# A change to a kernel

A Trainium2 kernel in Tile. Each change is traced through the code before it is run; then its result is given, and at the end why.

## The inputs

From the reference program:

~~~python
D_MODEL = 1024
BATCH = 1
SEQ = 256
DEPTH = 2
CHUNK = 64
N_META = 16
CONV_WIDTH = 31
POOL_WINDOWS = (2, 4, 8, 16)
N_POOL_GROUPS = len(POOL_WINDOWS)
POOL_GROUP = D_MODEL // N_POOL_GROUPS
D_FF = 2816
N_EXPERTS = 8
TOP_K = 2
D_FF_EXPERT = 3584
N_MIX_A = (DEPTH + 1) // 2
N_MIX_B = DEPTH // 2
N_DENSE = (DEPTH + 1) // 2
N_MOE = DEPTH // 2
RMS_EPS = 1e-6
LN_EPS = 1e-5
DEPTH_2 = 1
HEAD_DIM = 64
NSA_HEADS = 8
NSA_KV_GROUPS = 2
NSA_HPG = NSA_HEADS // NSA_KV_GROUPS
NSA_WIDTH = NSA_HEADS * HEAD_DIM
NSA_KV_WIDTH = NSA_KV_GROUPS * HEAD_DIM
CMP_LEN = 32
CMP_STRIDE = 16
CMP_HIDDEN = 2 * HEAD_DIM
SLC_BLOCK = 64
SLC_TOPN = 16
WINDOW = 512
MOBA_HEADS = 8
MOBA_WIDTH = MOBA_HEADS * HEAD_DIM
MOBA_BLOCK = 256
MOBA_TOPK = 3
TOTAL_HEADS = NSA_HEADS + MOBA_HEADS
Q_CHUNK = 32
COL_WIDTHS = (NSA_WIDTH, 6 * NSA_KV_WIDTH, 3 * NSA_HEADS, NSA_WIDTH, 3 * MOBA_WIDTH, MOBA_WIDTH, 2 * D_MODEL)
DEPTH_3 = 1
LRU_W = 256
LRU_BLOCKS = 4
LRU_BLOCK_W = LRU_W // LRU_BLOCKS
def setup_inputs(seed=0):
    out = dict(first_inputs(seed))
    for name, value in second_inputs(seed + 1).items():
        if name != "x":
            out[name + "_2"] = value
    for name, value in third_inputs(seed + 2).items():
        if name != "x":
            out[name + "_3"] = value
    return out
def setup_inputs(seed=0):
    import zlib
    import numpy as np
    out = dict(_drawn_inputs(seed))
    spreads = {}
    factors = {'cmp_pe_k_2': 8.0,
     'norm_mix_g_3': 5.151,
     'lru_ba_3': 26.22,
     'lru_bx_3': 8.0,
     'mlstm_ig_b_3': 64.0,
     'norm_ffn_g_3': 5.549,
     'final_norm_g_3': 7.673}
    for name, (base, spread) in spreads.items():
        noise = np.random.default_rng([zlib.crc32(name.encode()), seed]).standard_normal(out[name].shape)
        drawn = base * np.exp(spread * noise) if base else spread * noise
        out[name] = __import__('jax').numpy.asarray(drawn.astype(out[name].dtype))
    for name, factor in factors.items():
        out[name] = (out[name] * factor).astype(out[name].dtype)
    return out
~~~

## The kernel

This version passes the check below. Parts that the changes do not touch are left out, as marked.

~~~python
# ... lines 1 to 3 stand in the diff
import concourse.tile as tile
from concourse import mybir
F32 = mybir.dt.float32
F32R = mybir.dt.float32r
I32 = mybir.dt.int32
AF = mybir.ActivationFunctionType
OP = mybir.AluOpType
AX = mybir.AxisListType
PSUM = bass.MemoryType.PSUM
P = 128
D = 1024
KC = D // P
SEQ = 256
NMETA = 16
T0 = SEQ + NMETA
TAPS = 31
FF = 2816
NE = 8
FE = 3584
HD = 64
# ... lines 24 to 29 stand in the diff
class Kit:
    def __init__(self, ctx, tc):
        self.tc, self.nc = tc, tc.nc
        self.rows, self.pre, self.done, self.pieces, self.wide, self.turn = {}, {}, {}, 2, True, 0
        self.const = ctx.enter_context(tc.tile_pool(name="const", bufs=1, reuse_waits="tile"))
        self.bufs, self.order, self.nth = {"raw": 5, "big": 5}, ("raw",), 0
        self.rawp = ctx.enter_context(tc.tile_pool(name="rawp", bufs=1))
        self.hip = ctx.enter_context(tc.tile_pool(name="hip", bufs=3))
        self.lop = ctx.enter_context(tc.tile_pool(name="lop", bufs=2))
        self.ps = ctx.enter_context(tc.tile_pool(name="ps", bufs=1, space=PSUM))
        nc = self.nc
        jp = self.const.tile([P, P], F32, name="jp")
        nc.gpsimd.iota(jp, pattern=[[1, P]], base=0, channel_multiplier=-1,
                       allow_small_or_imprecise_dtypes=True)
        self.ident = self.const.tile([P, P], F32, name="ident")
        nc.vector.tensor_scalar(self.ident, jp, 0.0, None, op0=OP.is_equal)
        self.identr = self.const.tile([P, P], F32R, name="identr")
        nc.vector.tensor_copy(self.identr, self.ident)
        self.upper = self.const.tile([P, P], F32R, name="upper")
        nc.vector.tensor_scalar(self.upper, jp, 0.0, None, op0=OP.is_gt)
        self.jp = jp
        self.slots = self.const.tile([P, 2 * P], F32, name="slots")
        nc.gpsimd.iota(self.slots, pattern=[[1, 2 * P]], base=0, channel_multiplier=0,
# ... lines 53 to 63 left out
    def mm_tile(self, shape, name="mm"):
        self.turn = 1 - self.turn if self.wide else 0
        return self.ps.tile(shape, F32, tag=("mm", "sc")[self.turn], name=name, bufs=2)
    def sc_tile(self, shape, name="sc"):
        return self.ps.tile(shape, F32, tag="sc", name=name, bufs=2)
    def acc_tile(self, shape, name="acc"):
        return self.ps.tile(shape, F32, tag="acc", name=name, bufs=2)
    def tp_tile(self, shape, dt=F32, name="tp"):
        return self.ps.tile(shape, dt, tag="tp", name=name, bufs=2)
    def stream(self, parts, key=None, turn=False):
        if key in self.done:
            return self.done.pop(key)
        raw = self.pre.pop(key, None) if key is not None else None
        return self.parts_of(self.load(parts) if raw is None else raw, turn)
    def load(self, parts):
# ... lines 79 to 85 left out
        raw = self.raw_tile([P, a, n], self.order[self.nth % len(self.order)])
        self.nth += 1
        at = 0
        for v in parts:
            if parts[0].shape[1] == KC:
                nc.sync.dma_start(raw[:, :, at:at + v.shape[2]], v)
                at += v.shape[2]
# ... lines 93 to 99 left out
    def parts_of(self, raw, turn=False):
        nc = self.nc
        _, a, n = raw.shape
        hi = self.hip.tile([P, a, n], F32R, tag="whi", name="whi")
        lo = self.lop.tile([P, a, n], F32R, tag="wlo", name="wlo")
# ... lines 105 to 118 left out
    def mm3(self, out, lhi, llo, rhi, rlo, start, stop):
        mm = self.nc.tensor.matmul
        mm(out, lhi, rhi, start=start, stop=False)
        mm(out, lhi, rlo, start=False, stop=False)
        mm(out, llo, rhi, start=False, stop=stop)
    def split(self, hi, lo, src):
        self.nc.scalar.copy(hi, src)
        self.nc.vector.tensor_sub(lo, src, f(hi))
    def row_bcast(self, pool, vec, name):
        t = pool.tile([P, D], F32, name=name)
        self.nc.gpsimd.dma_start(t, bass.AP(tensor=vec.tensor, offset=vec.offset,
                                            ap=[[0, P], [1, D]]))
        return t
    def load_rows(self, queue, groups, vr):
        at = 0
        for _, ap in groups:
            for r0 in range(0, ap.shape[0], 16):
                r1 = min(r0 + 16, ap.shape[0])
                queue.dma_start(vr[at + r0:at + r1, 0:ap.shape[1]], ap[r0:r1])
            at += ap.shape[0]
    def load_vectors(self, name, queue, groups, vr, heat=0):
# ... lines 140 to 142 left out
        at = 0
        if any(ap.shape[1] < D for _, ap in groups):
            nc.vector.memset(vr[0:R], 0.0)
        for names, ap in groups:
            for k, n in enumerate(names):
                self.rows[n] = vec, at + k
            at += ap.shape[0]
        if queue:
            self.load_rows(queue, groups, vr)
        tp = self.tp_tile([P, KC, 64])
        if heat:
            self.heated = self.heat(self.onesr[:, None, :].to_broadcast([P, 4, P]), heat,
                                    tp.rearrange("p c r -> p (c r)"))
        for c in range(KC):
            nc.tensor.transpose(tp[:, c, 0:R], vr[0:R, c * P:(c + 1) * P], self.ident[0:R, 0:R])
        nc.vector.tensor_copy(vec, tp[:, :, 0:R])
    def v(self, name, c, k=0):
        vec, r = self.rows[name]
        return vec[:, c, r + k:r + k + 1]
    def gain_product(self, name, a, b):
        (va, ra), (vb, rb) = self.rows[a], self.rows[b]
        t = self.const.tile([P, KC, 1], F32, name=name)
        self.nc.vector.tensor_mul(t, va[:, :, ra:ra + 1], vb[:, :, rb:rb + 1])
        self.rows[name] = t, 0
    def add_square(self, pool, ss, x, c, tag="sq", bufs=2, acc=None):
        first = acc is not None and c == 0
        sq = acc if first else pool.tile(list(x.shape), F32, tag=tag, name="sq", bufs=bufs)
        self.nc.scalar.activation(sq, x, AF.Square)
        if acc is None:
# ... lines 172 to 180 left out
    def warm(self, func, after, square=False):
        junk = self.const.tile([1, 2], F32, name="warm", bufs=2)
        src = after[0:1, 0:1]
        if square:
            self.nc.scalar.activation(junk[:, 0:1], src, AF.Square)
            src = junk[:, 0:1]
        self.nc.scalar.activation(junk[:, 1:2], src, func)
    def heat(self, rhs, n, ps=None):
        ps = self.mm_tile([P, 512], name="heat") if ps is None else ps
        for _ in range(n):
            last = self.nc.tensor.matmul(ps, self.identr, rhs, start=True, stop=True)
        return last
# ... lines 193 to 198 stand in the diff
        nc = self.nc
        ss = pool.tile([P, 2], F32, name=name)
        for i in range(2):
            junk = pool.tile([P, D], F32, tag=tag, name="junk")
            nc.scalar.activation(junk, x[:, i, :], AF.Square, accum_out=ss[:, i:i + 1])
        nc.scalar.activation(ss, ss, AF.Sqrt, bias=self.eps[:, 0:1], scale=1.0 / D)
        nc.vector.reciprocal(ss, ss)
        return ss
    def row_norm_turn(self, pool, hi, lo, x, gain, tmp=None):
# ... lines 208 to 212 left out
        for c in range(KC):
            tp = self.tp_tile([P, 2 * P])
            for i in range(2):
                nc.tensor.transpose(tp[:, i * P:(i + 1) * P], xn[:, i, c * P:(c + 1) * P], self.ident)
            nc.scalar.activation(hi[:, c, :], tp, AF.Copy, scale=self.v(gain, c))
            nc.vector.scalar_tensor_tensor(lo[:, c, :], tp, self.v(gain, c), f(hi[:, c, :]),
                                           op0=OP.mult, op1=OP.subtract)
    def token_row(self, pool, s, name):
        d = pool.tile([P, 2, P], F32, tag="m", name="diag", bufs=2)
        for i in range(2):
            self.nc.vector.tensor_scalar(d[:, i, :], self.ident, s[:, i:i + 1], None, op0=OP.mult)
        ps = self.tp_tile([P, 2, P])
        self.nc.tensor.matmul(ps, self.ones, d, start=True, stop=True)
# ... lines 226 to 228 left out
    def gain_turn(self, hi, lo, x, gain):
        for c in range(KC):
            tp = self.tp_tile([P, 2 * P])
            for i in range(2):
                self.nc.tensor.transpose(tp[:, i * P:(i + 1) * P], x[:, i, c * P:(c + 1) * P], self.ident)
            self.gain_split(hi[:, c, :], lo[:, c, :], tp, gain, c)
    def proj_cols(self, w, hi, lo, n, evac, width=P, tile=None):
        whi, wlo = w
        for j in range(whi.shape[2] // width):
            ps = (tile or self.mm_tile)([P, n])
            s = slice(j * width, (j + 1) * width)
            for k in range(KC):
                self.mm3(ps[0:width], whi[:, k, s], wlo[:, k, s], hi[:, k, :], lo[:, k, :],
                         k == 0, k == KC - 1)
            evac(j, ps)
    def proj_rows(self, ws, hi, lo, evac):
        n = ws[0][0].shape[2]
        ps = [self.mm_tile([P, n], name=f"pr{i}") for i in range(2)]
        done = 0
        for whi, wlo in ws:
            for i in range(2):
                ts = slice(i * P, (i + 1) * P)
                for k in range(whi.shape[1]):
                    kk = done + k
                    self.mm3(ps[i], hi[:, kk, ts], lo[:, kk, ts], whi[:, k, :], wlo[:, k, :],
                             kk == 0, kk == KC - 1)
            done += whi.shape[1]
        for i in range(2):
            evac(i, ps[i])
    def turn_split(self, hi, lo, src, n):
        for c in range(n):
            tp = self.tp_tile([P, 2 * P])
# ... lines 261 to 263 left out
    def out_rows(self, w, hi, lo, nk, evac):
        ps = [[(self.mm_tile if i else self.acc_tile)([P, 512], name=f"po{i}{h}") for h in range(2)]
              for i in range(2)]
        for k0 in range(0, nk, 2):
            whi, wlo = self.stream(w[:, k0:k0 + 2, :])
            last = k0 + 2 == nk
            for i, h, k in (((i, h, k) for i in range(2) for h in range(2) for k in range(2)) if last else
                            ((i, h, k) for k in range(2) for i in range(2) for h in range(2))):
                ts, ns = slice(i * P, (i + 1) * P), slice(h * 512, (h + 1) * 512)
# ... lines 273 to 276 left out
def view(w):
    return w.rearrange("(k p) n -> p k n", p=P)
def first_dense(K, I, xT, r1, mixed):
    tc, nc = K.tc, K.nc
    with ExitStack() as s0:
# ... lines 282 to 319 left out
        with tc.tile_pool(name="conv", bufs=1, reuse_waits="tile") as cv:
            conformer(K, I, cv, uhi, ulo, r)
        r = main.tile([P, T0], F32, name="r2")
        with tc.tile_pool(name="ffn0", bufs=1, reuse_waits="tile") as fp:
# ... lines 324 to 352 left out
            own = [fp.tile([P, NF - KC, T0], F32R, name=f"h{n}") for n in ("hi", "lo")]
            hhi, hlo = ([o[:, k, :] for k in range(NF - KC)] + [u[:, k, :] for k in range(KC)]
                        for o, u in zip(own, (uhi, ulo)))
            WG, WU = view(I["ffn_w_gate"][0]), view(I["ffn_w_up"][0])
            gate_up_cols(K, fp, lambda t: WG[:, :, t * 256:(t + 1) * 256],
                         lambda t: WU[:, :, t * 256:(t + 1) * 256], vhi, vlo, r, hhi, hlo, T0)
            WD = view(I["ffn_w_down"][0])
            ss = K.tp_tile([P, T0], name="ss3")
            pw = [K.raw_tile([P, KC, 256], name=f"pw{n}", dt=F32R) for n in "hl"]
            K.split(*pw, K.load(I["pool_w_group"][0].rearrange("g (k p) n -> p (g k) n", p=P)))
            for t in range(4):
                pd = [K.acc_tile([P, T0], name=f"pd{j}") for j in range(2)]
                for k0 in range(0, NF, 8):
                    nk = min(8, NF - k0)
                    whi, wlo = K.stream(WD[:, k0:k0 + nk, t * 256:(t + 1) * 256])
# ... lines 368 to 378 left out
                xh, xl = (fp.tile([P, 2, T0], F32R, name=f"x{n}", bufs=2) for n in "hl")
# ... lines 380 to 390 left out
def conformer(K, I, cv, uhi, ulo, r):
# ... lines 392 to 403 left out
    def conv_tensor(c, taps=TAPS, between={}):
        pc = K.acc_tile([P, T0])
# ... lines 406 to 419 left out
    for t in range(4):
# ... lines 421 to 423 left out
        def ev_g(j, ps):
            sg = cv.tile([P, T0], F32, name="sg", bufs=2)
# ... lines 426 to 447 left out
    for c in half[2:]:
        pc = conv_tensor(c)
# ... lines 450 to 454 left out
    ps = K.mm_tile([P, T0])
    for i in half:
        nc.tensor.matmul(ps, K.mean_w, y[:, i, :], start=i == half[0], stop=i == half[-1])
    nc.scalar.activation(m0, ps, AF.Copy, scale=2.0)
    ss = K.tp_tile([P, T0], name="ssy")
    def about_mean(c, *args):
        pc = conv_tensor(c, *args)
# ... lines 462 to 477 left out
    about_mean(7, TAPS, {PC: lambda: [K.add_square(cv, ss, y[:, i, :], i, tag="sg") for i in half],
                         3 * PC: lambda: [add(c) for c in (4, 2, 3)]})
    add(7)
    K.heat(K.onesr[:, None, :].to_broadcast([P, 4, P]), 34)
# ... lines 482 to 487 left out
    K.warm(AF.Silu, var)
    rs = cv.tile([P, T0], F32, tag="up", name="rs", bufs=8)
    for c in range(KC):
        nc.vector.tensor_sub(y[:, c, :], y[:, c, :], dm)
    nc.vector.reciprocal(rs, var)
    for c in range(KC):
        nc.vector.tensor_mul(y[:, c, :], y[:, c, :], rs)
        nc.scalar.activation(y[:, c, :], y[:, c, :], AF.Silu, bias=K.v("ln_b", c), scale=K.v("ln_g", c))
        K.split(uhi[:, c, :], ulo[:, c, :], y[:, c, :])
def gate_up_cols(K, pool, wg_of, wu_of, uhi, ulo, r, hhi, hlo, n):
    nc = K.nc
    for t in range(FF // 256):
        wg = K.stream(wg_of(t))
        wu = K.stream(wu_of(t))
        sg = {}
        def ev_g(j, ps):
            s = pool.tile([P, n], F32, name="sgl", bufs=2)
            if r is None:
                nc.scalar.activation(s, ps, AF.Silu)
            else:
                nc.vector.tensor_mul(s, ps, r)
                nc.scalar.activation(s, s, AF.Silu)
            sg[j] = s
        def ev_u(j, ps):
            h = pool.tile([P, n], F32, name="hid", bufs=2)
            nc.vector.tensor_mul(h, ps, sg[j])
            if r is not None:
                nc.vector.tensor_mul(h, h, r)
            K.split(hhi[2 * t + j], hlo[2 * t + j], h)
        K.proj_cols(wg, uhi, ulo, n, ev_g)
        K.proj_cols(wu, uhi, ulo, n, ev_u)
def first_pool(K, xT, mixed, r):
    tc, nc = K.tc, K.nc
    with tc.tile_pool(name="pool", bufs=1, reuse_waits="tile") as pp:
        z = pp.tile([P, KC, NMETA + T0], F32, name="z")
        nc.gpsimd.memset(z[:, :, 0:NMETA], 0.0)
        for g in (0, 1, 3, 2):
            cs = slice(2 * g, 2 * g + 2)
            (nc.gpsimd if g == 3 else nc.vector).tensor_mul(z[:, cs, NMETA:], mixed[:, cs, :],
                                                            r[:, None, :].to_broadcast([P, 2, T0]))
            if g:
                nc.gpsimd.tensor_sub(xT[:, cs, NMETA:], xT[:, cs, NMETA:], z[:, cs, 2 * NMETA:])
        for g in range(4):
            cs, w = slice(2 * g, 2 * g + 2), 2 << g
            win = pp.tile([P, 2, T0], F32, name="win", bufs=2)
            if g == 0:
                nc.vector.tensor_sub(win, z[:, cs, NMETA - 1:NMETA + T0 - 1], z[:, cs, NMETA:])
            else:
                for j in range(2):
                    nc.vector.tensor_tensor_scan(win[:, j, :], z[:, 2 * g + j, NMETA:],
                                                 z[:, 2 * g + j, NMETA - w:NMETA + T0 - w], 0.0,
# ... lines 539 to 544 stand in the diff
        tc, nc = K.tc, K.nc
        self.comb = pool.tile([P, 2, NE], F32, name="comb")
        self.slot = pool.tile([P, 2, NE], F32, name="slot")
        self.rms = pool.tile([P, 2], F32, name="rms")
        self.sq = pool.tile([P, 2, 2], F32, name="sq")
        self.e = pool.tile([P, 2, 3], F32, name="e")
        self.t = pool.tile([P, 2, NE], F32, name="tc")
        self.over = pool.tile([1, 1], I32, name="over")
# ... lines 553 to 558 stand in the diff
            pl = K.mm_tile([NE, SEQ])
            def logits(c0, c1):
                for c in range(c0, c1):
                    nc.tensor.matmul(pl, wr[:, c, :], h3T[:, c, :], start=c == 0, stop=c == KC - 1)
            def turned(h, i, ps):
                ns = slice(h * 512, (h + 1) * 512)
                for q in range(4):
                    nc.tensor.transpose(ps[:, q * P:(q + 1) * P], h3T[:, 4 * h + q, i * P:(i + 1) * P], K.ident)
                nc.scalar.copy(self.xhi[:, i, ns], ps)
                nc.scalar.copy(row[:, i, ns], ps)
                nc.gpsimd.tensor_sub(self.xlo[:, i, ns], row[:, i, ns], f(self.xhi[:, i, ns]))
            logits(0, 4)
            turned(0, 0, K.tp_tile([P, 512]))
            logits(4, 6)
            turned(0, 1, K.tp_tile([P, 512]))
            logits(6, 8)
            LT = tmp.tile([NE, SEQ], F32, name="LT")
            nc.vector.tensor_copy(LT, pl)
            L = K.mm_tile([P, 2, NE])
            for i in range(2):
                nc.tensor.transpose(L[:, i, :], LT[:, i * P:(i + 1) * P], K.ident[0:NE, 0:NE])
            for i in range(2):
                turned(1, i, K.acc_tile([P, 512]))
            K.heat(self.xhi[:, 1, 0:512], HEAT2)
            self.choose(tmp, L, i8)
            for i in range(2):
                for h in range(2):
                    junk = tmp.tile([P, 512], F32, name="junk", bufs=2)
                    nc.scalar.activation(junk, row[:, i, h * 512:(h + 1) * 512], AF.Square,
                                         accum_out=self.sq[:, i, h:h + 1])
    def choose(self, tmp, L, i8):
        K = self.K
        nc = K.nc
        m = self.pool.tile([P, 2, 2], F32, name="m")
        ix = tmp.tile([P, 2, 2], F32, name="ix")
        oh = [self.pool.tile([P, 2, NE], F32, name=f"oh{k}") for k in range(2)]
        L2 = tmp.tile([P, 2, NE], F32, name="L2")
        t = tmp.tile([P, 2, NE], F32, name="t")
        cur = L
        for k in range(2):
            nc.vector.tensor_reduce(m[:, k, :], cur, axis=AX.X, op=OP.max)
            mb = m[:, k, :][:, :, None].to_broadcast([P, 2, NE])
            nc.vector.tensor_tensor(t, cur, mb, op=OP.is_lt)
            nc.vector.scalar_tensor_tensor(t, t, float(2 * NE), i8, op0=OP.mult, op1=OP.add)
            nc.vector.tensor_reduce(ix[:, k, :], t, axis=AX.X, op=OP.min)
            nc.vector.tensor_tensor(oh[k], i8, ix[:, k, :][:, :, None].to_broadcast([P, 2, NE]),
                                    op=OP.is_equal)
            if k == 0:
                nc.vector.scalar_tensor_tensor(L2, oh[0], -3e38, L, op0=OP.mult, op1=OP.add)
                cur = L2
        M = self.pool.tile([P, 2, NE], F32R, name="M")
        nc.vector.tensor_add(M, oh[0], oh[1])
        pp = K.mm_tile([P, 2, NE])
        nc.tensor.matmul(pp, K.upper, M, start=True, stop=False)
        nc.tensor.matmul(pp[:, 1, :], K.onesr, M[:, 0, :], start=False, stop=True)
# ... lines 614 to 625 stand in the diff
        nc.vector.tensor_add(self.rms, self.sq[:, :, 0], self.sq[:, :, 1])
        nc.scalar.activation(self.rms, self.rms, AF.Sqrt, bias=K.eps[:, 0:1], scale=1.0 / D)
        nc.vector.reciprocal(self.rms, self.rms)
        nc.vector.tensor_sub(e[:, :, 0], m[:, 1, :], m[:, 0, :])
        nc.vector.tensor_mul(e[:, :, 0], e[:, :, 0], self.rms)
        nc.scalar.activation(e[:, :, 0], e[:, :, 0], AF.Exp)
        nc.vector.tensor_scalar(e[:, :, 2], e[:, :, 0], 1.0, None, op0=OP.add)
        nc.vector.reciprocal(e[:, :, 1], e[:, :, 2])
        nc.vector.tensor_mul(e[:, :, 2], e[:, :, 0], e[:, :, 1])
# ... lines 635 to 652 stand in the diff
            for src in (self.xhi, self.xlo):
# ... lines 654 to 661 stand in the diff
                    self.combine()
            rp = K.tp_tile([P, 2])
            for j in range(2):
                for i in range(2):
# ... lines 666 to 680 stand in the diff
                n = 2048 // w
                for name, W in (("g", WG), ("u", WU)):
                    for k0 in range(0, KC, n):
                        yield (e, name, b, k0), W[:, k0:k0 + n, at:at + w]
            if b:
# ... lines 686 to 702 stand in the diff
                return
            n = views[key].shape[1] // 2
            for k in (0, n):
                part = views[key][:, k:k + n, :]
                raw = K.raw_tile([P, n, part.shape[2]], "more")
                parts = K.raw_tile([P, 2, n, part.shape[2]], "more", name="parts", dt=F32R)
                hi, lo = parts[:, 0], parts[:, 1]
                nc.sync.dma_start(raw, part)
                nc.scalar.copy(hi, raw)
                nc.vector.tensor_sub(lo, raw, f(hi))
                yield k, n, hi, lo
        def run_down(d):
            for b, hh, hl in d:
                for q0 in range(0, 4, 2):
                    for q, h, w in ((at + i, h, (whi[:, i], wlo[:, i])) for at, n, whi, wlo in tile_of("d", b + q0)
                                    for i in range(n) for h in range(2)):
# ... lines 719 to 725 stand in the diff
            for n in "gu":
                ps = pgu[n] = [K.mm_tile([P, 512]) for _ in halves]
                for k0 in range(0, KC, 2048 // width):
                    for k, hi, lo in ((k0 + at + i, whi[:, i, :], wlo[:, i, :])
# ... lines 730 to 741 stand in the diff
            K.pieces = 1
            if b == len(BLOCKS) - 1:
                then()
            if down is not None:
# ... lines 746 to 751 stand in the diff
                hh = pool.tile([P, 512], F32R, name="mhh", bufs=2)
                hl = pool.tile([P, 512], F32R, name="mhl", bufs=2)
                K.split(hh, hl, tp)
                down.append((start // P + 4 * h, hh, hl))
        run_down(down)
        for h in range(2):
            ns = slice(h * 512, (h + 1) * 512)
            yh = pool.tile([P, 512], F32R, tag="mhh", name="yh", bufs=2)
            yl = pool.tile([P, 512], F32R, tag="mhl", name="yl", bufs=2)
            K.split(yh, yl, py[h])
# ... lines 762 to 777 stand in the diff
    nc.scalar.dma_start(wr, view(I["moe_w_router"][0]))
    for c in range(KC):
        nc.gpsimd.tensor_scalar(wr[:, c, :], wr[:, c, :], K.v("ffn1", c), None, op0=OP.mult)
    i8 = pool.tile([P, 2, NE], F32, name="i8")
    nc.gpsimd.iota(i8, pattern=[[0, 2], [1, NE]], base=0, channel_multiplier=0,
                   allow_small_or_imprecise_dtypes=True)
    return wr, i8
def first_moe(K, I, h3T, row, router, routed, ahead, cap=P):
    tc, nc = K.tc, K.nc
    with ExitStack() as s0:
        pool = s0.enter_context(tc.tile_pool(name="moe", bufs=1, reuse_waits="tile"))
        K.more, K.bufs["more"] = s0.enter_context(tc.tile_pool(name="more", bufs=1, reuse_waits="tile")), 2
        moe = Moe(K, I, pool, h3T, row, *router, K.slots)
        routed()
        K.order, K.nth = TURNS, 0
        with tc.tile_pool(name="moe_a", bufs=1, reuse_waits="tile") as work:
            for n, (key, part) in enumerate(islice(moe.tiles(0), TURNS.index("more"))):
# ... lines 795 to 805 stand in the diff
def second_loads(I):
    W = view(I["w_in_2"][0])
    return [[W[:, :, 0:128], W[:, :, 256:384]], [W[:, :, 128:256], W[:, :, 384:512]],
            W[:, :, 512:768], [W[:, :, 768:896], W[:, :, 1024:1152]]]
def second_block(K, I, x, rows):
    tc, nc = K.tc, K.nc
    W = view(I["w_in_2"][0])
    sl = slopes()
    with ExitStack() as s0:
        b2 = s0.enter_context(tc.tile_pool(name="b2", bufs=1, reuse_waits="tile"))
        uhi = K.raw_tile([P, KC, SEQ], name="uhi", dt=F32R)
        ulo = K.raw_tile([P, KC, SEQ], name="ulo", dt=F32R)
        first = second_loads(I)
        w = K.stream(first[0], "b20", turn=True)
        K.gain_turn(uhi, ulo, x, "fpre2")
        st = b2.tile([P, 2, 2], F32, name="st")
        g = K.rows["gfin_row"]
# ... lines 823 to 825 left out
        for n, t in enumerate((x, xg)):
            for i in range(2):
                junk = b2.tile([P, D], F32, tag="vr", name="junk")
                nc.scalar.activation(junk, t[:, i, :], AF.Square, scale=D ** -0.5, accum_out=st[:, n, i:i + 1])
        nc.vector.tensor_scalar(st[:, 0], st[:, 0], 1e-6, None, op0=OP.add)
        nc.vector.scalar_tensor_tensor(st[:, 1], st[:, 0], 1e-6, st[:, 1], op0=OP.mult, op1=OP.add)
        nc.scalar.activation(st, st, AF.Sqrt)
        known = nc.vector.reciprocal(st, st)
        s = st[:, 1]
# ... lines 835 to 837 left out
        def cols(c0, out, scale, n=2):
            K.proj_cols(K.stream(W[:, :, c0:c0 + n * P]), uhi, ulo, SEQ,
                        lambda j, ps: nc.vector.tensor_mul(out(j), ps, scale))
        qa = b2.tile([P, 4, SEQ], F32, tag="qa", name="qa")
        for t in range(2):
            if t:
                with tc.issue_after(known.ins):
                    w = K.stream(first[1], "b21", turn=True)
            K.proj_cols(w, uhi, ulo, SEQ, lambda j, ps: nc.vector.tensor_mul(qa[:, 2 * t + j, :], ps, sb8))
        kv = b2.tile([P, 2, SEQ], F32, tag="kb", name="kv")
        with tc.issue_after(known.ins):
            w = K.stream(first[2], "b22", turn=True)
# ... lines 850 to 853 left out
        K.proj_cols(K.stream(first[3], "b23"), uhi, ulo, SEQ,
                    lambda j, ps: nc.vector.tensor_mul(kT[:, j, :], ps, sb))
        for i in range(2):
            nc.vector.tensor_scalar(x[:, i, :], xg[:, i, :], st[:, 0, i:i + 1], None, op0=OP.mult)
        dm = b2.tile([P, 3 * P], F32, name="dm")
        nc.gpsimd.iota(dm[:, P:], pattern=[[-1, SEQ]], base=P, channel_multiplier=1,
                       allow_small_or_imprecise_dtypes=True)
        nc.gpsimd.affine_select(out=dm[:, P:], in_=dm[:, P:], pattern=[[-1, SEQ]], base=P,
# ... lines 862 to 869 left out
        K.wide = False
# ... lines 871 to 928 left out
        ys.append([b2.tile([P, 4, SEQ], F32R, tag=t, name=f"yb{t}") for t in ("qa", "vr")])
# ... lines 930 to 935 left out
        sg = [K.raw_tile([P, 8, SEQ], name=f"sg{b}") for b in range(2)]
# ... lines 937 to 943 left out
        for b, n in enumerate(("w_branch_a_2", "w_branch_b_2")):
            for t in range(2):
                whi, wlo = K.stream(view(I[n][0])[:, :, t * 512:(t + 1) * 512])
# ... lines 947 to 958 left out
        K.wide = True
        g = K.row_bcast(rows, I["norm_post_2"][0], "g")
        K.warm(AF.Sqrt, sg[1][:, 0, :], square=True)
        rs = b2.tile([P, 2, 3], F32, name="rso")
        r = b2.tile([P, 2, D], F32, tag="y0", name="r")
        def ev_out(i, h, ps):
            ns = slice(h * 512, (h + 1) * 512)
# ... lines 966 to 968 left out
            if h:
# ... lines 970 to 972 left out
                for h in range(2):
                    ns = slice(h * 512, (h + 1) * 512)
# ... lines 975 to 977 left out
def rows_of(K, W, c0, uhi, ulo, evac, n=512):
    step = 2048 // n
    K.proj_rows([K.stream(W[:, k:k + step, c0:c0 + n]) for k in range(0, KC, step)], uhi, ulo, evac)
def compress(K, I, b2, kv, kc, vblk):
# ... lines 982 to 985 left out
    for b, n in enumerate("kv"):
        src = I[f"cmp_w1_{n}_2"][0].rearrange("l d e -> d l e")
# ... lines 988 to 993 left out
    tp = K.tp_tile([P, 32])
# ... lines 995 to 998 left out
    for b in range(2):
        bs = slice(b * HD, (b + 1) * HD)
        for g in range(2):
            kg = kv[bs, g, :]
            src = bass.AP(tensor=kg.tensor, offset=kg.offset, ap=[list(kg.ap[0]), [1, 32], [16, 15]])
# ... lines 1004 to 1015 left out
    tp = K.tp_tile([P, 2, 2, 16])
# ... lines 1017 to 1019 left out
    hv = b2.tile([P, 4, 2, 16], F32, name="hv")
# ... lines 1021 to 1030 left out
    nc.gpsimd.iota(own, pattern=[[16, 2], [32, 4], [1, 16]], base=0, channel_multiplier=-1,
                   allow_small_or_imprecise_dtypes=True)
# ... lines 1033 to 1040 left out
    nc.gpsimd.iota(dist, pattern=[[P, 2], [-16, 15]], base=-31, channel_multiplier=1,
                   allow_small_or_imprecise_dtypes=True)
# ... lines 1043 to 1046 left out
    p = b2.tile([P, 2, 4, 2, 16], F32, name="pc")
# ... lines 1048 to 1059 left out
    nc.vector.tensor_reduce(m, pv, axis=AX.X, op=OP.max)
# ... lines 1061 to 1065 left out
    nc.vector.tensor_reduce(m, pv, axis=AX.X, op=OP.add)
# ... lines 1067 to 1073 left out
    tp = K.tp_tile([P, 2, P])
# ... lines 1075 to 1077 left out
def attend(K, b2, dm, po, sl, qk, v, gate, start, stop):
# ... lines 1079 to 1084 left out
        ps = K.sc_tile([P, 3 * P])
# ... lines 1086 to 1088 left out
    tiles = (slice(0, P), slice(P, 3 * P))
# ... lines 1090 to 1101 left out
        tp = K.tp_tile([P, 3 * P])
# ... lines 1103 to 1117 left out
def third_mix(K, I, x):
    tc, nc = K.tc, K.nc
    W = view(I["w_in_3"][0])
    with ExitStack() as s0:
# ... lines 1122 to 1132 left out
        def cols(c0, out, scale, n=256, width=P, w=None):
            K.proj_cols(w or K.stream(W[:, :, c0:c0 + n]), uhi, ulo, SEQ,
                        lambda j, ps: nc.vector.tensor_mul(out(j), ps[0:width], scale[0:width]), width)
# ... lines 1136 to 1161 left out
        K.wide = False
# ... lines 1163 to 1172 left out
        ys = [[b3.tile([P, 2, SEQ], F32R, name=f"y{n}{b}") for n in "hl"] for b in range(3)]
# ... lines 1174 to 1184 left out
        rows_of(K, W, 2056, uhi, ulo, ev_sv, n=256)
# ... lines 1186 to 1192 left out
        sg = [K.raw_tile([P, 8, SEQ], name=f"sg{b}") for b in range(3)]
# ... lines 1194 to 1200 left out
        for b in (1, 2, 0):
            whi, wlo = K.stream(view(I[("w_out_lru_3", "w_out_mlstm_3", "w_out_sb_3")[b]][0]))
# ... lines 1203 to 1214 left out
        K.wide = True
        K.warm(AF.Sqrt, sg[0][:, 0, :], square=True)
        K.out_rows(view(I["w_o_3"][0]), mhi, mlo, KC, lambda i, h, ps: add_half(nc, x, i, h, ps, 0.5))
def add_half(nc, x, i, h, ps, scale):
    ns = slice(h * 512, (h + 1) * 512)
# ... lines 1220 to 1259 left out
        ps = K.sc_tile([P, 2, 2 * P])
# ... lines 1261 to 1263 left out
        ps = K.sc_tile([P, 2, P])
# ... lines 1265 to 1272 left out
def mlstm(K, I, pool, causal, qk, gio, mv, mo, y):
# ... lines 1274 to 1280 left out
    nc.vector.tensor_scalar(upto, K.jp, 0.0, None, op0=OP.is_ge)
    tp = K.tp_tile([P, 2, 8])
# ... lines 1283 to 1298 left out
    tp = K.tp_tile([4, SEQ])
# ... lines 1300 to 1305 left out
    tp = K.tp_tile([P, 2, 4])
# ... lines 1307 to 1326 left out
        ps = K.sc_tile([P, 3 * P])
# ... lines 1328 to 1334 left out
    for i in range(2):
# ... lines 1336 to 1341 left out
        hv = hb[:, i, :].rearrange("p (h d) -> p h d", h=4)
# ... lines 1343 to 1388 left out
def third_ffn(K, I, x, out, rows):
    tc, nc = K.tc, K.nc
    with tc.tile_pool(name="ffn3", bufs=1, reuse_waits="tile") as fp:
# ... lines 1392 to 1406 left out
        def ev(i, h, ps):
            add_half(nc, x, i, h, ps, 1.0)
            ns = slice(h * 512, (h + 1) * 512)
# ... lines 1410 to 1425 left out
def body(tc, I, out):
    nc = tc.nc
    with ExitStack() as ctx:
        K = Kit(ctx, tc)
        cols = ctx.enter_context(ExitStack())
        cp = cols.enter_context(tc.tile_pool(name="cols", bufs=1, side="right"))
# ... lines 1432 to 1435 left out
        cp = cols.enter_context(tc.tile_pool(name="cols2", bufs=1, side="right", reuse_waits="tile"))
        router = router_weights(K, I, cp)
        first_pool(K, xT, mixed, r1)
        rows = ctx.enter_context(tc.tile_pool(name="rows", bufs=1, reuse_waits="tile"))
        row = rows.tile([P, 2, D], F32, name="row")
        def ahead():
            K.order = ("raw",)
            K.rows["gfin_row"] = K.row_bcast(rows, I["final_norm_g"], "g")
            for k, parts in enumerate(second_loads(I)):
                K.pre[f"b2{k}"] = K.load(parts)
# ... lines 1446 to 1464 left out
    arrays, I = {}, {}
# ... lines 1466 to 1468 left out
        I[name] = nc.dram_tensor(f"in_{name}_dram", a.shape, mybir.dt.from_np(a.dtype),
                                 kind="ExternalInput").ap()
# ... lines 1471 to 1475 left out
~~~

## The check

Each version is built for the chip and then run in the instruction-level simulator with its race detector on. The run must end, and the outputs must be finite and agree with the reference within bounds. A version can fail by a data race, a semaphore race, a deadlock, NaN or inf, wrong values, a read of memory that it has not written, or a refusal by the build. The simulator fills memory that was never written with NaN and refuses most reads of bytes that still belong to an earlier tile. Tile gives a tile its slot at its first write; tiles of one tag take their slots in the order in which the code first writes them, while other ready work may be reordered; a deadlock over slots is found when the kernel is built.

## Change 1, to the kernel above

~~~diff
--- before.py
+++ after.py
@@ -1,3 +1,4 @@
+from collections import namedtuple
 from contextlib import ExitStack
 from itertools import islice
 import concourse.bass as bass
@@ -24,6 +25,7 @@
 BIG = 1e30
 TURNS = ("raw", "big") * 5 + ("more",) * 2
 BLOCKS = ((0, 1024), (1024, 1024), (2048, 1024), (3072, 512))
+HALF, FEW = 64, 3
 HEAT0, HEAT1, HEAT2 = 10, 34, 8
 def f(x):
     return x.bitcast(F32)
@@ -193,6 +195,8 @@
     def gain_split(self, hi, lo, src, gain, c):
         g = self.v(gain, c)
         inst = self.nc.scalar.activation(hi, src, AF.Copy, scale=g)
+        if lo is None:
+            return inst
         self.nc.vector.scalar_tensor_tensor(lo, src, g, f(hi), op0=OP.mult, op1=OP.subtract)
         return inst
     def row_rstd(self, pool, x, name="rr", tag="junk"):
@@ -539,6 +543,7 @@
                                                  op0=OP.add, op1=OP.subtract)
             nc.vector.scalar_tensor_tensor(xT[:, cs, NMETA:], win[:, :, NMETA:], 1.0 / w, xT[:, cs, NMETA:],
                                            op0=OP.mult, op1=OP.add)
+Expert = namedtuple("Expert", "few number key slot comb")
 class Moe:
     def __init__(self, K, I, pool, h3T, row, wr, i8, slots):
         self.K, self.I, self.pool, self.row = K, I, pool, row
@@ -553,6 +558,14 @@
         self.xhi = pool.tile([P, 2, D], F32R, name="xhi")
         self.xlo = pool.tile([P, 2, D], F32R, name="xlo")
         self.iota = slots
+        self.iota2 = K.jp
+        for y in range(2):
+            nc.vector.tensor_copy(self.iota2[:, y * HALF:(y + 1) * HALF], slots[:, 0:HALF])
+        self.cnt = pool.tile([P, NE], F32, name="cnt")
+        self.past = pool.tile([P, 2, NE], F32, name="past")
+        self.rank = pool.tile([P, NE - 1, NE - 1], F32, name="rank")
+        self.by_rank = {n: pool.tile([P, 2, NE - 1], F32, name=f"{n}r") for n in ("slot", "comb")}
+        self.order = pool.tile([1, NE - 1], I32, name="order")
         with ExitStack() as s:
             tmp = s.enter_context(tc.tile_pool(name="route", bufs=1, reuse_waits="tile"))
             K.heat(K.onesr[:, None, :].to_broadcast([P, 4, P]), HEAT1)
@@ -614,12 +627,41 @@
         nc.vector.tensor_scalar(t, f(M), 1.0, -4.0 * SEQ, op0=OP.subtract, op1=OP.mult)
         nc.vector.tensor_add(self.slot, pp[:, 0:2, :], t)
         self.m, self.oh = m, oh
-        mx = tmp.tile([P, 1], F32, name="mx")
         pc = K.tp_tile([P, NE])
         for i in range(2):
             nc.tensor.matmul(pc, K.onesr, M[:, i, :], start=i == 0, stop=i == 1)
-        nc.vector.tensor_reduce(mx, pc, axis=AX.X, op=OP.max)
-        nc.vector.tensor_copy(self.over, mx[0:1, :])
+        nc.vector.tensor_copy(self.cnt, pc)
+        self.i8 = i8
+    def sort(self):
+        nc, N = self.K.nc, NE - 1
+        t = self.pool.tile([P, N, N], F32, name="sort")
+        u = self.pool.tile([P, NE], F32, name="sortu")
+        v = self.pool.tile([P, NE], F32, name="sortv")
+        i8 = self.i8[:, 0, :]
+        rows = lambda x: x[:, :, None].to_broadcast([P, N, N])
+        cols = lambda x: x[:, None, :].to_broadcast([P, N, N])
+        nc.vector.scalar_tensor_tensor(u, self.cnt, float(NE), i8, op0=OP.mult, op1=OP.subtract)
+        nc.vector.tensor_tensor(t, cols(u[:, 1:NE]), rows(u[:, 1:NE]), op=OP.is_lt)
+        nc.vector.memset(v[:, 0:1], float(N))
+        nc.vector.tensor_reduce(v[:, 1:NE], t, axis=AX.X, op=OP.add)
+        nc.vector.tensor_tensor(self.rank, cols(v[:, 1:NE]), rows(i8[:, 0:N]), op=OP.is_equal)
+        nc.vector.tensor_tensor(t, self.rank, cols(i8[:, 1:NE]), op=OP.mult)
+        nc.vector.tensor_reduce(u[:, 1:NE], t, axis=AX.X, op=OP.add)
+        nc.vector.tensor_copy(self.order, u[0:1, 1:NE])
+        self.ranked("slot", self.slot)
+        nc.vector.tensor_scalar(v, v, float(FEW) - 0.5, None, op0=OP.is_lt)
+        nc.vector.tensor_scalar(v, v, float(HALF - P), float(P), op0=OP.mult, op1=OP.add)
+        nc.vector.tensor_tensor(self.past, self.slot, v[:, None, :].to_broadcast([P, 2, NE]), op=OP.subtract)
+        nc.vector.tensor_sub(v, self.cnt, v)
+        nc.vector.tensor_reduce(u[:, 0:1], v, axis=AX.X, op=OP.max)
+        nc.vector.tensor_scalar(u[:, 0:1], u[:, 0:1], 0.0, None, op0=OP.max)
+        nc.vector.tensor_copy(self.over, u[0:1, 0:1])
+    def ranked(self, name, src):
+        nc, N = self.K.nc, NE - 1
+        t = self.pool.tile([P, N, N], F32, name="sort")
+        for i in range(2):
+            nc.vector.tensor_tensor(t, self.rank, src[:, i, 1:NE][:, None, :].to_broadcast([P, N, N]), op=OP.mult)
+            nc.vector.tensor_reduce(self.by_rank[name][:, i, :], t, axis=AX.X, op=OP.add)
     def combine(self):
         K, nc, m, oh = self.K, self.K.nc, self.m, self.oh
         e, t = self.e, self.t
@@ -635,18 +677,20 @@
         nc.vector.tensor_mul(self.comb, oh[0], e[:, :, 1][:, :, None].to_broadcast([P, 2, NE]))
         nc.vector.tensor_mul(t, oh[1], e[:, :, 2][:, :, None].to_broadcast([P, 2, NE]))
         nc.vector.tensor_add(self.comb, self.comb, t)
-    def pair(self, pool, e0, base):
+        self.ranked("comb", self.comb)
+    def pair(self, pool, two, base=0, first=False):
         K = self.K
         nc = K.nc
-        first = e0 == 0
+        few = two[1].few
         sel = self.pool.tile([P, 2, 2 * P], F32R, name="sel")
-        selT = pool.tile([P, 2, SEQ], F32R, name="selT", bufs=2)
+        turned = []
         gh = pool.tile([P, KC, 2 * P], F32R, name="gh", bufs=1)
         gl = pool.tile([P, KC, 2 * P], F32R, name="gl", bufs=1)
         for i in range(2):
             for j in range(2):
-                nc.vector.tensor_scalar(sel[:, i, j * P:(j + 1) * P], self.iota[:, base:base + P],
-                                        self.slot[:, i, e0 + j:e0 + j + 1], None, op0=OP.is_equal)
+                nc.vector.tensor_scalar(sel[:, i, j * P:(j + 1) * P],
+                                        self.iota2 if two[j].few else self.iota[:, base:base + P],
+                                        two[j].slot(i), None, op0=OP.is_equal)
         for c in range(KC):
             cs = slice(c * P, (c + 1) * P)
             ps = (K.acc_tile if first and c % 2 else K.tp_tile)([P, 2 * P])
@@ -654,8 +698,15 @@
                 for i in range(2):
                     nc.tensor.matmul(ps, src[:, i, cs], sel[:, i, :], start=src is self.xhi and i == 0,
                                      stop=src is self.xlo and i == 1)
-            last = K.gain_split(gh[:, c, :], gl[:, c, :], ps, "ffn1", c)
+            if few:
+                last = K.gain_split(gh[:, c, 0:P + HALF], None, ps[:, 0:P + HALF], "ffn1", c)
+                for at, n, out in ((0, P, gl[:, c, 0:P]), (P, HALF, gh[:, c, P + HALF:])):
+                    nc.vector.scalar_tensor_tensor(out, ps[:, at:at + n], K.v("ffn1", c), f(gh[:, c, at:at + n]),
+                                                   op0=OP.mult, op1=OP.subtract)
+            else:
+                last = K.gain_split(gh[:, c, :], gl[:, c, :], ps, "ffn1", c)
         rs = pool.tile([P, 2], F32, name="rs", bufs=2)
+        fold = pool.tile([P, HALF], F32, name="foldr", bufs=1)
         def finish():
             if first:
                 with K.tc.issue_after(last.ins):
@@ -666,15 +717,21 @@
                     nc.tensor.matmul(rp[:, j:j + 1], f(sel[:, i, j * P:(j + 1) * P]), self.rms[:, i:i + 1],
                                      start=i == 0, stop=i == 1)
             nc.vector.tensor_copy(rs, rp)
+            if few:
+                nc.vector.tensor_scalar(fold, K.ident[:, 0:HALF], rs[:, 1:2], None, op0=OP.mult)
+                nc.vector.scalar_tensor_tensor(fold, K.ident[:, HALF:P], rs[:, 1:2], fold, op0=OP.mult, op1=OP.add)
             tp = K.tp_tile([P, 2, SEQ], F32R)
             for j in range(2):
                 for i in range(2):
                     nc.tensor.transpose(tp[:, j, i * P:(i + 1) * P], sel[:, i, j * P:(j + 1) * P], K.identr)
-            nc.vector.tensor_copy(selT, f(tp))
-        return gh, gl, selT, rs, finish
-    def tiles(self, e):
+            turned.append(pool.tile([P, 2, SEQ], F32R, name="selT", bufs=1))
+            nc.vector.tensor_copy(turned[0], f(tp))
+        return gh, gl, turned, rs, fold, finish
+    def tiles(self, e, key=None):
         I = self.I
-        WG, WU, WD = (view(I[n][0, e]) for n in ("moe_w_gate", "moe_w_up", "moe_w_down"))
+        WG, WU, WD = (I[n][0, bass.ds(e, 1)].rearrange("o (k p) n -> p (o k) n", p=P)
+                      for n in ("moe_w_gate", "moe_w_up", "moe_w_down"))
+        e = e if key is None else key
         for b in range(len(BLOCKS) + 1):
             if b < len(BLOCKS):
                 at, w = BLOCKS[b]
@@ -686,17 +743,23 @@
                 at, w = BLOCKS[b - 1]
                 for q0 in range(at // P, (at + w) // P, 2):
                     yield (e, "d", q0), WD[:, q0:q0 + 2, :]
-    def expert(self, pool, e, j, gathered, then):
+    def expert(self, pool, e, j, gathered, then, first=False):
         K = self.K
         nc = K.nc
-        gh, gl, selT, rs, finish = gathered
+        gh, gl, turned, rs, fold, finish = gathered
         r = rs[:, j:j + 1]
         js = slice(j * P, (j + 1) * P)
         py = [K.acc_tile([P, 512], name=f"py{h}") for h in range(2)]
         down = None
-        views = dict(self.tiles(e))
+        views = dict(self.tiles(e.number, e.key))
+        def mm(out, hi, lo, whi, wlo, start, stop):
+            if e.few:
+                nc.tensor.matmul(out, hi, whi, start=start, stop=False)
+                nc.tensor.matmul(out, hi, wlo, start=False, stop=stop)
+            else:
+                K.mm3(out, hi, lo, whi, wlo, start, stop)
         def tile_of(*key):
-            key = e, *key
+            key = e.key, *key
             if not self.narrow:
                 whi, wlo = K.stream(views[key], key)
                 yield 0, whi.shape[1], whi, wlo
@@ -719,7 +782,7 @@
                         k = b + q0 + q
                         qs = slice((q0 + q) * P, (q0 + q + 1) * P)
                         ns = slice(h * 512, (h + 1) * 512)
-                        K.mm3(py[h], hh[:, qs], hl[:, qs], w[0][:, ns], w[1][:, ns], k == 0, k == FE // P - 1)
+                        mm(py[h], hh[:, qs], None if e.few else hl[:, qs], w[0][:, ns], w[1][:, ns], k == 0, k == FE // P - 1)
         for b, (start, width) in enumerate(BLOCKS):
             pgu = {}
             halves = range(width // 512)
@@ -730,12 +793,18 @@
                                       for at, m, whi, wlo in tile_of(n, b, k0) for i in range(m)):
                         for h in halves:
                             ns = slice(h * 512, (h + 1) * 512)
-                            K.mm3(ps[h], gh[:, k, js], gl[:, k, js], hi[:, ns], lo[:, ns], k == 0, k == KC - 1)
+                            mm(ps[h], gh[:, k, js], gl[:, k, js], hi[:, ns], lo[:, ns], k == 0, k == KC - 1)
             if b == j == 0:
                 finish()
             sgs = []
             for h in halves:
                 sg = pool.tile([P, 512], F32, name="msg", bufs=2)
+                if e.few:
+                    su = pool.tile([P, 512], F32, tag="mhl", name="msu", bufs=2)
+                    nc.scalar.copy(sg, pgu["g"][h])
+                    nc.vector.tensor_copy(su, pgu["u"][h])
+                    sgs.append((sg, su))
+                    continue
                 nc.scalar.activation(sg, pgu["g"][h], AF.Silu, scale=r)
                 nc.vector.scalar_tensor_tensor(sg, pgu["u"][h], r, sg, op0=OP.mult, op1=OP.mult)
                 sgs.append(sg)
@@ -746,6 +815,20 @@
                 run_down(down)
             down = []
             for h in halves:
+                if e.few:
+                    tp = K.tp_tile([P, 2, 4 * HALF])
+                    for y in range(2):
+                        for q in range(4):
+                            nc.tensor.matmul(tp[:, y, q * HALF:(q + 1) * HALF], sgs[h][y][:, q * P:(q + 1) * P],
+                                             fold, start=True, stop=True)
+                    st = sgs[h][0][:, 0:4 * HALF]
+                    nc.scalar.activation(st, tp[:, 0, :], AF.Silu)
+                    nc.vector.tensor_mul(st, st, tp[:, 1, :])
+                    hh = pool.tile([P, 512], F32R, name="mhh", bufs=2)
+                    hv = hh.rearrange("p (q x s) -> p q x s", q=4, x=2)
+                    K.split(hv[:, :, 0, :], hv[:, :, 1, :], st.rearrange("p (q s) -> p q s", q=4))
+                    down.append((start // P + 4 * h, hh, None))
+                    continue
                 tp = K.tp_tile([P, 512])
                 for q in range(4):
                     nc.tensor.transpose(tp[:, q * P:(q + 1) * P], sgs[h][:, q * P:(q + 1) * P], K.ident)
@@ -762,16 +845,35 @@
             for i in range(2):
                 ts = slice(i * P, (i + 1) * P)
                 ps = K.tp_tile([P, 512])
-                nc.tensor.matmul(ps, selT[:, j, ts], yh, start=True, stop=False)
-                nc.tensor.matmul(ps, selT[:, j, ts], yl, start=False, stop=True)
-                nc.vector.scalar_tensor_tensor(self.row[:, i, ns], ps, self.comb[:, i, e:e + 1],
+                nc.tensor.matmul(ps, turned[0][:, j, ts], yh, start=True, stop=False)
+                nc.tensor.matmul(ps, turned[0][:, j, ts], yl, start=False, stop=True)
+                nc.vector.scalar_tensor_tensor(self.row[:, i, ns], ps, e.comb(i),
                                                self.row[:, i, ns], op0=OP.mult, op1=OP.add)
-    def run(self, pool, base, narrow=False):
-        self.narrow = narrow
-        cur = [self.pair(pool, 0, base)]
-        for e in range(NE):
-            more = e % 2 and e + 1 < NE
-            self.expert(pool, e, e % 2, cur[-1], lambda: more and cur.append(self.pair(pool, e + 1, base)))
+    def run(self, pool):
+        self.narrow = False
+        numbers = [None] * (NE - 1)
+        def expert(q, few):
+            return Expert(few, numbers[q], f"r{q}", lambda i: self.by_rank["slot"][:, i, q:q + 1],
+                          lambda i: self.by_rank["comb"][:, i, q:q + 1])
+        self.sort()
+        for q in range(NE - 1):
+            numbers[q] = self.K.nc.values_load(self.order[0:1, q:q + 1], engines=(mybir.EngineType.SP,),
+                                               min_val=1, max_val=NE - 1)
+        turns = [self.fixed(0, self.slot)]
+        for q, few in ((0, True), (3, False), (1, True), (4, False), (2, True), (5, False), (6, False)):
+            turns.append(expert(q, few))
+        self.go(pool, turns, 0, True)
+    def fixed(self, e, slot):
+        return Expert(False, e, e, lambda i: slot[:, i, e:e + 1], lambda i: self.comb[:, i, e:e + 1])
+    def run_past(self, pool, base):
+        self.narrow = True
+        self.go(pool, [self.fixed(e, self.past) for e in range(NE)], base, False)
+    def go(self, pool, turns, base, first):
+        cur = [self.pair(pool, turns[0:2], base, first)]
+        for n, e in enumerate(turns):
+            more = n % 2 and n + 1 < NE
+            self.expert(pool, e, n % 2, cur[-1],
+                        lambda: more and cur.append(self.pair(pool, turns[n + 1:n + 3], base)))
 def router_weights(K, I, pool):
     nc = K.nc
     wr = pool.tile([P, KC, NE], F32, name="wr")
@@ -795,11 +897,12 @@
                 K.pre[key] = K.load(part)
                 if n < 2:
                     K.done[key] = K.parts_of(K.pre.pop(key))
+            moe.run(work)
             most = nc.values_load(moe.over[0:1, 0:1], min_val=0, max_val=SEQ)
-            with tc.If(most > cap):
-                moe.run(work, P, narrow=True)
-            moe.run(work, 0)
-        ahead()
+            ahead()
+            for base in (0, P):
+                with tc.If(most > base):
+                    moe.run_past(work, base)
     K.pieces = 2
 def slopes():
     return [float(2.0 ** (-8.0 * i / 16)) for i in range(1, 17)]
~~~

### Trace

1. The diff, hunk by hunk.
 - `namedtuple` import; `HALF, FEW = 64, 3`.
 - `gain_split` returns early when `lo is None`.
 - `Expert` tuple. `Moe.__init__`: `iota2` is `K.jp`, rewritten; new pool tiles `cnt`, `past`, `rank`, `by_rank`, `order`.
 - `choose`: `mx`/`over` removed, `cnt` kept, `i8` stored. New `sort` and `ranked`; `combine` ends with `ranked("comb", ...)`.
 - `pair`: takes two experts; a few-token half of `gh`/`gl`; `foldr` tile; `selT` goes from 2 buffers to 1 and is created in `finish`.
 - `tiles`: weight views through `bass.ds(e, 1)`, keys separate from numbers.
 - `expert`: local `mm`, few-token path through tags `msg`, `mhl`, `mhh`, `tp`.
 - `run`, `fixed`, `run_past`, `go`: new order of experts, register-held numbers.
 - `first_moe`: main run first, then `ahead()`, then two conditional overflow runs.

2. The sort. With N = 7, `t[a,b] = u[b] < u[a]`, and `u = 8*cnt - index`. Counts are at most 256, so u is exact in fp32, and indices 1..7 keep the values distinct. The sum over b is the number of smaller experts, so `v` for experts 1..7 is a permutation of 0..6. `rank[q,e]` is 1 where `v[e] == q`; its product with `i8[1:8]` reduces to the expert number, 1..7. That agrees with `min_val=1, max_val=NE - 1`. Expert 0 has `v = 7`. The arithmetic closes.

3. Capacity and overflow. `v < 2.5` gives 1 for ranks 0, 1, 2; `v*(64-128)+128` gives 64 for these and 128 for the rest. `past = slot - v`; unselected tokens carry +4*SEQ = 1024 and stay outside every window. The largest `past` is below 192 and the two bases cover 0..255. `over = max(cnt - v, 0)`. First-run tokens have negative `past` and match nothing. No token is counted twice or missed.

4. Turn order: `fixed 0`, r0 few, r3, r1 few, r4, r2 few, r5, r6. Pairs are (0,r0), (r3,r1), (r4,r2), (r5,r6), so the few expert always has j = 1, and `two[1].few` is right for all four. `numbers[q]` is loaded before `expert(q, few)` evaluates it; q is a parameter of `expert`, so no late binding occurs.

5. The few path by shapes. `iota2` columns hold 0..63 twice, so `sel` column 128+s and column 192+s both pick slot s. `gh[:, c, 0:192]` gets high parts; `gl[:, c, 0:128]` gets the low part of j = 0; `gh[:, c, 192:256]` gets the low part of columns 128..191. The reads are `ps[:, 128:192]` and `gh[:, c, 128:192]`, both 64 wide. The projection with stationary `gh[:, k, 128:256]` gives rows 0..63 from hi and 64..127 from lo. `fold[p, s]` is `rs` at p = s and p = 64+s, so `sg.T @ fold` adds both halves and scales each. `gl[:, 128:256]` is unwritten, but `mm` for a few expert never passes `lo` to a matmul. Sound.

6. Down path of a few expert. `hv` is `[p, q, x, s]`; high at x = 0, low at x = 1, so each 128-column slice of `hh` holds 64 high and 64 low rows. `selT` has ones in both rows s and 64+s, so the output product adds them. `mm` gets `None` for `lo` and does not use it.

7. PSUM. `tp_tile([P, 2, 4 * HALF])` is 512 fp32, one 2 KiB bank. Each of the eight matmuls uses `start=True, stop=True` on disjoint columns. The Trainium skill's page on PSUM says that such a start clears has-written bits over the bank but not data, so finished columns survive.

8. Does a tag deadlock? In a few block, two `msg` and two `mhl` tiles are written; `run_down(down)` then reads the preceding `mhh` tiles before new `mhh` tiles are written. `st` aliases `msg` and is written after all four q matmuls of that half. `yl` (tag `mhl`) comes after every `su` read. No cycle in the printed order.

9. `selT` with one buffer: `finish()` runs at b = 0 of the next pair's j = 0, after the preceding expert's last `selT` reads in code order. `fold` is first written in `finish` too, so it does not take its slot while the old expert's last block still reads the earlier one. In the last pair and in overflow runs `fold` is neither written nor read.

10. Overflow and prefetch. `ahead()` loads second-block pieces before the `If`. In a narrow run `tile_of` uses `raw_tile(..., "more")`, not the raw turns, so these loads are not consumed. `K.order` is already restored by `ahead`. Keys of `fixed` are 0..7 and match the static views.

11. `self.i8 = i8`: the tile comes from `router_weights(K, I, cp)`, whose pool hangs on the `cols` stack. `sort` reads it in `moe.run(work)`, after `routed()`. Does `routed()` close that pool? If so, `sort` uses the tile after its pool is closed. The body of `routed` and the call in `body` are left out, so this remains open.

12. `iota2`. `self.iota2 = K.jp` is a second name for the constant, not a copy. Then `nc.vector.tensor_copy(self.iota2[:, y * HALF:(y + 1) * HALF], slots[:, 0:HALF])` for y = 0, 1 overwrites all 128 columns. Who reads `jp` afterwards? `ident` and `upper` are computed in `Kit.__init__` and are separate tiles, so they survive.

13. But `mlstm` contains `nc.vector.tensor_scalar(upto, K.jp, 0.0, None, op0=OP.is_ge)`. Built as iota with pattern [[1, P]] and `channel_multiplier=-1`, `jp[p, c]` was c - p, and `upto` an upper triangle with diagonal. `mlstm` belongs to the third block, after `first_moe`. It now sees c mod 64, which is at least 0 everywhere: `upto` is 1 in all 128x128 entries. At p = 127, c = 0 the old value was -127 and gave 0; now 0 gives 1.

14. Could anything restore `jp`? The only printed writer of c - p is the iota in `Kit.__init__`, once. Tile orders the read after the overwrite, so no race is reported; the read simply returns the new bytes. A mask named `upto` that selects earlier positions becomes a full sum, so the prefix quantities of the mLSTM include later tokens. The values stay finite unless an unseen line overflows; the exact use of `upto` is in left-out lines.

15. Ranking. The overwritten `K.jp` follows from printed lines on every schedule, and reaches the output through the third block as finite, wrong numbers. The `i8` lifetime of step 11 stays open, since its deciding line is not printed. Expert routing, folding, PSUM and tags hold. The forecast is wrong values from the mLSTM mask.

Verdict before the run: it gives wrong values (chance of passing: 9 in 100).

### Result

The version produced NaN or inf.

~~~text
NonfiniteError: dt.float32@Z_31836_set:[[1536, 128], [1, 768]]_acted has 18 nonfinite elements, 0.018310546875%
~~~

## Trying a fix

Steps 12 and 13 found it: `K.jp` is overwritten through `self.iota2`. The message's 18 nonfinite elements of 128 by 768 are an activation result, likely one that follows a mask built from `K.jp`. Regenerating `jp` after `run_past` serves every later reader without another tile.

~~~diff
--- before.py
+++ after.py
@@ -904,4 +904,6 @@
                 with tc.If(most > base):
                     moe.run_past(work, base)
+    nc.gpsimd.iota(K.jp, pattern=[[1, P]], base=0, channel_multiplier=-1,
+                   allow_small_or_imprecise_dtypes=True)
     K.pieces = 2
 def slopes():
~~~

The same iota as in `Kit.__init__` restores c - p after the last use of `iota2`, and Tile orders it after those reads and before `mlstm` reads `K.jp`. No tile is added, so space stays as it was. The remaining risk is a second fault: the `i8` lifetime of step 11, or an unseen source of the nonfinite elements. The build and the run got past the first block, which makes the former less likely. Chance of passing: 83 in 100.

The patched version passed the check.

The pass confirms that restoring c - p cures the fault; a chip was not tried. `mlstm` is the only later reader of `K.jp` in the printed lines, and the left-out lines may hold another. It does not prove which activation failed: that it follows a mask built from `K.jp` is a guess at left-out lines. "The build and the run got past the first block" rests on that same guess. The patch adds a wait of the new iota for the last readers of `iota2` and leaves the alias standing. A separate tile for `self.iota2` in `Moe.__init__` would be another place to mend.

## Why change 1 failed

The rule comes from the code: `self.iota2 = K.jp` binds a second name to the same tile, so a write through either changes the bytes that both read. Before the change no printed line wrote `jp` after the iota in `Kit.__init__`, and that protected `upto`. Tile orders the overwrite before the later read, so this is plain wrong data and no race. A chip would compute with the same mask and be harmed too (not run).

The trace in hindsight. Steps 12 and 13 reached the cause. Step 14 still left room for an overflow: "The values stay finite unless an unseen line overflows". Step 15 dropped that condition and forecast "finite, wrong numbers", which is the false step: finiteness was assumed without a bound on what the sums feed. The printed code gave warning: the inputs carry `'norm_mix_g_3': 5.151`, which enlarges what the third block's projections give, and left-out lines may read `K.jp` too. Where sums keep an exponent bounded, a mask that breaks the sums can break the bound on the exponent. That made overflow at least as live a result as finite error, although the printed lines do not fix which comes first.

Step 11 left the life of `i8` open. The patched version keeps `self.i8 = i8` as it was and passes, so that read did no harm that the check can see. The placing of `fold` in step 9 stands as well: it is written in `finish`, ahead of its few-token readers, and the patched version leaves it there.

To carry over. When a change rewrites a shared constant through a new name, find every later reader of the old name. Where such a reader builds a mask for sums that may be exponentiated, weigh overflow beside finite wrong values.
